# A change to a kernel

A Trainium2 kernel in raw Bass. Each change is traced through the code before it is run; then its result is given, and at the end why.

## The inputs

From the reference program:

~~~python
D_MODEL = 2048
BATCH = 1
SEQ = 512
DEPTH = 1
DEC_BATCH = 8
DEC_SEQ = 1
PAST_LEN = 2048
PAGE_SIZE = 128
MIX_WIDTH = D_MODEL
ATTN_WIDTH = MIX_WIDTH // 2
N_ATTN_HEADS = 8
DV = ATTN_WIDTH // N_ATTN_HEADS
DK = DV // 2
D_INNER = MIX_WIDTH - ATTN_WIDTH
SSM_HEADDIM = 64
N_SSM_HEADS = D_INNER // SSM_HEADDIM
N_GROUPS = 2
HEADS_PER_GROUP = N_SSM_HEADS // N_GROUPS
D_STATE = 128
CONV_W = 4
CONV_DIM = D_INNER + 2 * N_GROUPS * D_STATE
CHUNK = 128
Q_BLOCK = 128
D_FF = 4 * D_MODEL
PLE_DIM = 256
D_PROJ = 3 * ATTN_WIDTH + D_INNER + CONV_DIM + N_SSM_HEADS
NORM_EPS = 1e-6
SUBLN_EPS = 1e-5
kernel_name = "hymba_diffattn_ssd_step"
~~~

The reference program's inputs, by name, type and shape:

~~~text
x_prompt: float32 [1, 512, 2048]
x_sample: float32 [8, 1, 2048]
p_prompt: float32 [1, 1, 512, 256]
p_sample: float32 [1, 8, 1, 256]
cache_k: float32 [1, 160, 128, 8, 128]
cache_v: float32 [1, 160, 128, 8, 128]
page_table: int32 [8, 16]
state_ssm: float32 [1, 8, 16, 64, 128]
state_conv: float32 [1, 8, 3, 1536]
g_mix: float32 [1, 2048]
w_in: float32 [1, 2048, 5648]
lambda_q1: float32 [1, 64]
lambda_k1: float32 [1, 64]
lambda_q2: float32 [1, 64]
lambda_k2: float32 [1, 64]
w_subln: float32 [1, 128]
conv_w: float32 [1, 4, 1536]
conv_b: float32 [1, 1536]
dt_bias: float32 [1, 16]
a_log: float32 [1, 16]
d_skip: float32 [1, 16]
w_ssm_norm: float32 [1, 1024]
w_out: float32 [1, 2048, 2048]
g_ffn: float32 [1, 2048]
w_up: float32 [1, 2048, 8192]
w_down: float32 [1, 8192, 2048]
w_ple: float32 [1, 256, 2048]
w_ple_norm: float32 [1, 2048]
w_ple_gate: float32 [1, 2048, 2048]
g_final: float32 [2048]
~~~

## The kernel

This version passes the check below. Parts that the changes do not touch are left out, as marked.

~~~python
from contextlib import ExitStack
import concourse.bass as bass
from concourse import mybir
F32 = mybir.dt.float32
F32R = mybir.dt.float32r
I32 = mybir.dt.int32
ALU = mybir.AluOpType
ACT = mybir.ActivationFunctionType
AX = mybir.AxisListType.X
P = 128
D_MODEL = 2048
KT = D_MODEL // P
SEQ = 512
NB = 8
T = SEQ + NB
# ... lines 16 to 18 left out
PAGES = PAST // P
POOL = NB * PAGES + NB * PAGES // 4
AW = 1024
# ... lines 22 to 29 left out
CONV_DIM = 1536
CW = 4
CT = CONV_DIM // P
D_PROJ = 3 * AW + 1024 + CONV_DIM + NSH
# ... lines 34 to 43 left out
TZ = 16
TY = 8
JOBS = CT + 8
# ... lines 47 to 58 left out
def at(c, k, i):
    return c if i is None else i * k + c
class Chain:
    def __init__(self, eng, sem):
        self.eng, self.sem, self.n = eng, sem, 0
# ... lines 64 to 67 left out
def build(nc, d, d_out):
    ctx = ExitStack()
    with ctx:
        base = (nc.sbuf_base + 31) // 32 * 32
        sizes = [("RAW", 8192), ("WH", 8192), ("WL", 8192), ("UH", 33280), ("UL", 33280),
                 ("PJ", PT * T * 4), ("XX", 37504), ("CC", 9216)]
# ... lines 74 to 77 left out
        def sb(name, shape, dt, where, delta=0):
            return nc.alloc_sbuf_tensor_at(name, [P] + shape, dt, offset=off[where] + delta)[:]
        raw = sb("raw", [2, 1024], F32, "RAW")
# ... lines 81 to 84 left out
        pj = sb("pj", [PT, T], F32, "PJ")
# ... lines 86 to 99 left out
        gcol = const("gcol", [G_CB + CT])
        cwcol = const("cwcol", [CW * CT])
        cst = const("cst", [CT, NB * 3])
        dtt = const("dtt", [T])
        lamc = const("lamc", [4, DK])
        lams = const("lams", [8])
        epsc = const("epsc", [2])
        ssx = const("ssx", [8])
        hcol = const("hcol", [4])
        rowm = const("rowm", [NB])
        nmx = const("nmx", [3, 2])
        sums = const("sums", [3, 2])
        ptab = const("ptab", [NB * PAGES], I32)
        rsum = const("rsum", [3, 2])
        halfs = const("halfs", [2])
        xt = sb("xt", [QB, D_MODEL], F32, "PJ")
        xs = sb("xs", [D_MODEL], F32, "PJ", 32768)
        junk = sb("junk", [D_MODEL], F32, "XX")
        junk2 = sb("junk2", [D_MODEL], F32, "XX", 25088)
        rdiag = sb("rdiag", [QB, P], F32, "XX", 8192)
        grow = sb("grow", [P], F32, "XX", 16384)
        cwrow = sb("cwrow", [P], F32, "XX", 16896)
        cstrow = sb("cstrow", [CONV_DIM], F32, "XX", 17408)
        kpage = sb("kpage", [4, AW], F32, "XX")
        sc = sb("sc", [NB, PAGES + 1, 16], F32, "XX", 16384)
        qbc = sb("qbc", [2, AW], F32, "XX", 25088)
# ... lines 126 to 132 stand in the diff
        vtok = sb("vtok", [QB, AW], F32, "UH", 16384)
        kstok = sb("kstok", [AW], F32, "UH", 36864)
        vstok = sb("vstok", [AW], F32, "UH", 40960)
        xbtok = sb("xbtok", [CONV_DIM], F32, "UH", 45056)
        dist = sb("dist", [896], F32, "UH", 51200)
        alibi = sb("alibi", [896], F32, "UH", 54784)
        wd = sb("wd", [NB, PAGES + 1, NH], F32, "UH", 58368)
        dbias = sb("dbias", [PAGES, 16], F32, "XX", 25088)
        dmx = sb("dmx", [P], F32, "XX", 26112)
        ddiag = sb("ddiag", [P], F32, "XX", 26624)
        drc = sb("drc", [P], F32, "XX", 27136)
        ddist = sb("ddist", [PAGES], F32, "XX", 27648)
        dm1 = sb("dm1", [1], F32, "XX", 27712)
        qk = sb("qk", [NH, NB], F32, "XX", 33280)
        sn = sb("sn", [16], F32, "XX", 37440)
        bcc = sb("bcc", [2, NB, NS], F32, "UH", 16384)
        acsh = sb("acsh", [SEQ], F32R, "UH", 28672)
        acsl = sb("acsl", [SEQ], F32R, "UH", 30720)
        bcj = sb("bcj", [NS], F32, "UH", 24576)
        stt = sb("stt", [2, NB, NS], F32, "XX", 16384)
        bx = sb("bx", [NB, NS], F32, "XX", 24576)
        tmp = sb("tmp", [2, T], F32, "XX", 28672)
        acs = sb("acs", [SEQ], F32, "XX", 32832)
# ... lines 156 to 160 left out
            t = sb(name, shape, F32, "XX", mpos[0])
# ... lines 162 to 183 left out
        xd = sb("xd", [QB, AW], F32, "UH", 32768)
        xdd = sb("xdd", [QB, AW], F32, "XX")
        sall = sb("sall", [QB, AW], F32, "UH")
# ... lines 187 to 195 left out
        oacc = sb("oacc", [AW], F32, "WL", 4096)
# ... lines 197 to 201 left out
        cs4 = sb("cs4", [CT, NB, 3], F32, "UH", 43168)
        csr = sb("csr", [CT, NB], F32, "UH", 44320)
        hT = pj[:, 0:KT, :]
        eT = pj[:, KT:2 * KT, :]
        xt3 = sb("xt3", [QB, D_MODEL], F32, "PJ", KT * T * 4)
        xs3 = sb("xs3", [D_MODEL], F32, "PJ", 2 * KT * T * 4)
        yt = sb("yt", [QB, D_MODEL], F32, "PJ", KT * T * 4)
        ys = sb("ys", [D_MODEL], F32, "PJ", 2 * KT * T * 4)
        hh = sb("hh", [2, 4, T], F32R, "PJ", KT * T * 4)
        hl = sb("hl", [2, 4, T], F32R, "PJ", (KT + 8) * T * 4)
# ... lines 212 to 220 left out
        q_scr = nc.dram_tensor("q_scr", (NB, AW), F32, kind="Internal").ap()
# ... lines 222 to 225 left out
        def sem(name):
            names[name] = ctx.enter_context(nc.semaphore(name))
            return names[name]
        raw_landed = [sem("raw_landed0"), sem("raw_landed1")]
        hi_ready, lo_ready, w_used = sem("hi_ready"), sem("lo_ready"), sem("w_used")
        group_free = sem("group_free")
        dve_step, act_step, pool_step = sem("dve_step"), sem("act_step"), sem("pool_step")
        s_x = sem("x_landed")
        s_xs, s_small, s_rest = sem("xs_landed"), sem("gains_landed"), sem("small_rest_landed")
        s_const, s_gt, s_gc = sem("consts_ready"), sem("gain_turned"), sem("gain_copied")
        s_sq, s_ss, s_rt = sem("squares_of_vector"), sem("squares_summed"), sem("rstd_by_token")
        s_rb, s_rd = sem("rstd_spread"), sem("rstd_copied")
        s_xT, s_uh, s_ul = sem("x_turned"), sem("u_hi"), sem("u_lo")
        s_xsT, s_us = sem("xs_turned"), sem("us_done")
        s_qt, s_qtc, s_qscr, s_qbc = sem("q_turned"), sem("q_rows"), sem("q_stored"), sem("q_spread")
        s_pt = sem("page_table_landed")
        s_kp = [sem(f"k_landed{i}") for i in range(4)]
        s_km, s_kr = sem("k_multiplied"), sem("k_reduced")
        s_zst, s_zout = sem("z_staged"), sem("z_stored")
        s_kt, s_vt, s_kto, s_vto = sem("k_turned"), sem("v_turned"), sem("k_rows"), sem("v_rows")
        s_rt3 = sem("rows_turned")
        s_kso, s_vso = sem("ks_rows"), sem("vs_xb_rows")
        s_out = sem("outputs_stored")
        s_kst_out = sem("k_prompt_stored")
# ... lines 250 to 256 stand in the diff
        s_lam, s_lame = sem("lam_products"), sem("lam_exp")
        a_s, a_b, a_nm, a_e = sem("scores"), sem("biased"), sem("neg_max"), sem("exp_done")
        a_rs, a_e1, a_w, a_t = sem("inv_sum"), sem("second_scaled"), sem("weights"), sem("w_turned")
        a_wt, a_o, a_oc = sem("w_turned_copied"), sem("attn_out"), sem("attn_out_copied")
        n_q, n_s, n_rt, n_o = sem("head_sq"), sem("head_sum"), sem("head_root"), sem("head_normed")
        c_dv, c_de = sem("conv_dec_sum"), sem("conv_dec_sigmoid")
        c_i, c_v, c_e, c_m = sem("conv_first"), sem("conv_sum"), sem("sigmoid_ready"), sem("conv_act")
        d_v, d_s = sem("dt_vector_steps"), sem("dt_scalar_steps")
        e_t, e_c, e_dx = sem("turned_steps"), sem("copied_steps"), sem("decay_exp_states")
        e_xt, e_xd, e_xdd = sem("x_rows_turned"), sem("x_rows"), sem("x_rows_decayed")
        e_bc, e_cb, e_cbc = sem("b_rows"), sem("cb_product"), sem("cb_copied")
        e_st, e_sm, e_sc = sem("states"), sem("state_decayed"), sem("state_ready")
        f_a, f_d, f_e, f_c = sem("acs_spread"), sem("seg"), sem("seg_exp"), sem("acs_exp")
        f_m, f_cm, f_y, f_yc = sem("mask_product"), sem("c_decayed"), sem("y_product"), sem("y_ready")
        f_cv = sem("c_decayed_odd")
        f_ft, f_fc = sem("final_turned"), sem("final_copied")
        g_bc, g_bs, g_bb = sem("bc_rows"), sem("bc_stored"), sem("bc_spread")
        g_xd = sem("x_dt")
        g_in = [sem("st_landed0"), sem("st_landed1")]
        g_c, g_r = sem("st_times_c"), sem("st_reduced")
        g_bd = sem("b_dot_c")
        u_in, u_n, u_out = sem("b_st_reloaded"), sem("st_new"), sem("st_stored")
        gated_at = lambda t: t + 1 if t < 4 else t + 2
# ... lines 280 to 286 stand in the diff
        h_pl = sem("p_lo")
        h_e, h_q, h_a = sem("h_ready"), sem("sq_ready"), sem("sq_added")
        h_s, h_rt = sem("norm_sum"), sem("norm_root")
        m_t, m_q, m_l = sem("relu_scaled"), sem("hidden_hi"), sem("hidden_lo")
        p_e, p_q = sem("e_ready"), sem("first_half_squared")
        x_i, x_m = sem("e_rstd_ready"), sem("e_scaled")
        x_e, x_r, x_h = sem("gate_sigmoid"), sem("gate_times_e"), sem("h_final")
        y_g, y_s, y_t, y_c = sem("gfin_landed"), sem("y_rstd"), sem("y_turned"), sem("y_copied_act")
        y_p, y_d = sem("y_gained_pool"), sem("y_copied_dve")
        Y_BANKS = (4, 5, 6, 7, 1, 2, 3)
        def y_quarter(u):
            q, r_ = u // 4, u % 4
            n = P if q < QB else NB
            dst = yt[:, q] if q < QB else ys[0:NB]
            c0, c1 = r_ * 512, (r_ + 1) * 512
            return ps[0:n, Y_BANKS[u % 7], :], dst[:, c0:c1], ssx[0:n, q:q + 1], gfin[0:n, c0:c1]
        y_out = sem("y_stored")
        block = ctx.enter_context(nc.Block())
        UN = NH * QB
        def wcols(w, row, col, rows=512, cols=256):
            return w[bass.ds(row, rows), bass.ds(col, cols)].rearrange("(k p) n -> p k n", p=P)
        w_in, w_out, w_up, w_down = d["w_in"][0], d["w_out"][0], d["w_up"][0], d["w_down"][0]
        w_ple, w_gate = d["w_ple"][0], d["w_ple_gate"][0]
# ... lines 310 to 318 left out
        def _(sp):
# ... lines 320 to 322 left out
            def load(src, c, per=0, i=None, elems=1024, k=4):
                sp.wait_ge(lo_ready, at(c + 1, per, i))
                dst = raw[:, c % 2, 0:elems].rearrange("p (k n) -> p k n", k=k)
                sp.dma_start(dst, src).then_inc(raw_landed[c % 2], 16)
            def load_in(c, i=None, per=8):
                g, k = c // 4, c % 4
                load(wcols(w_in, 512 * k, at(256 * g, 64 * per, i)), c, per, i)
            def pages(c, i):
                for pg in range(2 * c, 2 * c + 2):
                    idx = sp.value_load(ptab[0:1, bass.ds(at(pg, 32, i), 1)], min_val=0, max_val=POOL - 1)
                    sp.wait_ge(s_kr, at(pg + 1, 32, i))
                    sp.dma_start(kpage[:, pg % 4, :], d["cache_k"][0][bass.ds(idx, 1)]
                                 .rearrange("o t h d -> (o t) (h d)")).then_inc(s_kp[pg % 4], 16)
            def spread_q(b, i):
                if b:
                    sp.wait_ge(s_km, at(16 * (b - 1) + 1, 32, i))
                sp.dma_start(qbc[:, b % 2], q_scr[bass.ds(at(b, 2, i), 1), :].to_broadcast([P, AW]))\
                    .then_inc(s_qbc, 16)
            sp.dma_start(ptab[0:1, :], d["page_table"].rearrange("b g -> (b g)").unsqueeze(0)).then_inc(s_pt, 16)
# ... lines 342 to 344 left out
            with sp.Fori(0, 2) as i:
                for j in range(8):
                    load_in(4 + j, i)
            sp.wait_ge(s_qscr, 16)
            spread_q(0, None)
            pages(0, None)
            with sp.Fori(0, 3) as i:
                for j in range(16):
                    if j % 8 == 4:
                        spread_q(j // 8 + 1, i)
                    pages(j + 1, i)
                    load_in(20 + j, i, 16)
            for j in range(48, 64):
                if j == 52:
                    spread_q(7, None)
                if j < 63:
                    pages(j + 1, None)
                load_in(20 + j)
            for c in range(84, SL_DT):
                load_in(c)
            for c in range(2):
                sp.wait_ge(lo_ready, SL_DT + c + 1)
                sp.dma_start(raw[:, c % 2, :].rearrange("p (k n) -> p k n", k=8)[:, :, 0:NSH],
                             wcols(w_in, 1024 * c, D_PROJ - NSH, 1024, NSH)).then_inc(raw_landed[c % 2], 16)
# ... lines 369 to 393 stand in the diff
            sp.dma_start(d_out["k_sample"][0, :, 0].rearrange("b h d -> b (h d)"), kstok[0:NB, :])\
                .then_inc(s_out, 16)
            sp.wait_ge(s_vso, 1)
            sp.dma_start(d_out["v_sample"][0, :, 0].rearrange("b h d -> b (h d)"), vstok[0:NB, :])\
                .then_inc(s_out, 16)
            sp.wait_ge(s_vso, 3)
# ... lines 400 to 419 stand in the diff
            sp.dma_start(d_out["ssm_prompt"][0, 0].rearrange("(t h) p n -> (h p) t n", h=2), fst)\
                .then_inc(s_out, 16)
            for t in range(6):
                sp.wait_ge(g_c, t + 1)
                sp.dma_start(stt[:, t % 2], src[(t + 2) * P:(t + 3) * P]).then_inc(g_in[t % 2], 16)
            sp.wait_ge(g_r, 8)
            sp.dma_start(ptok, d["p_prompt"][0, 0].rearrange("(q p) n -> p q n", p=P)).then_inc(h_p, 16)
            sp.dma_start(pstok[0:NB, :], d["p_sample"][0, :, 0]).then_inc(h_p, 16)
            sp.wait_ge(z_s, 2)
            sp.wait_ge(f_yc, 8)
            sp.wait_ge(z_q, dec_squared_at[1])
            for q in range(QB):
                sp.dma_start(xt3[:, q, :], d["x_prompt"][0, q * P:(q + 1) * P, :]).then_inc(h_x, 16)
            sp.dma_start(xs3[0:NB, :], d["x_sample"][:, 0, :]).then_inc(h_x, 16)
            with sp.Fori(0, 7) as i:
                for j in range(4):
                    load_out(SL_OUT + 4 + j, i)
            def load_up(n, chunk, per_c, per_n, i):
                for j in range(8):
                    g, k = j // 4, j % 4
                    load(wcols(w_up, 512 * k, at(512 * chunk + 256 * g, 512 * per_c, i)), n + j, per_n, i)
            def load_down(n, chunk, per_c, per_n, i):
                for j in range(8):
                    load(wcols(w_down, at(512 * chunk, 512 * per_c, i), 256 * j), n + j, per_n, i)
# ... lines 444 to 455 left out
            with sp.Fori(0, 8) as i:
                for j in range(4):
                    load(wcols(w_gate, 512 * j, at(0, 256, i)), SL_GATE + j, 4, i)
# ... lines 459 to 472 left out
        def _(act):
            A = act.activation
            chain = Chain(act, act_step)
            act.sem_inc(s_zout, 16)
# ... lines 477 to 482 left out
            act.dma_start(grow[G_CB:G_CB + CT], vec("conv_b")).then_inc(s_small, 16)
            act.dma_start(cwrow[0:CW * CT], d["conv_w"][0].rearrange("j (t p) -> (j t) p", p=P))\
# ... lines 485 to 492 left out
            def hi(c, per=0, i=None, elems=1024):
                act.wait_ge(raw_landed[c % 2], at(16 * (c // 2 + 1), 8 * per, i))
                act.wait_ge(w_used, at(c + 1, per, i))
# ... lines 496 to 521 left out
            for c in range(4, 90):
# ... lines 523 to 532 left out
                if c in (53, 57, 61, 65):
                    m = (c - 53) // 4
                    act.wait_ge(s_zst, m + 1)
                    act.dma_start(z_scr[2 * m:2 * m + 2].rearrange("t p n -> p t n"), zst).then_inc(s_zout, 16)
# ... lines 537 to 577 left out
            def a_tap(j):
# ... lines 579 to 583 left out
                A(yb[:, j % 4, 0:SEQ], pj[:, TX + j, 0:SEQ], ACT.Identity,
                  bias=gcol[:, G_CB + j:G_CB + j + 1],
                  scale=cwcol[:, 3 * CT + j:3 * CT + j + 1]).then_inc(c_i, 1)
            def a_sigmoid(j):
                if j >= 4:
                    act.wait_ge(c_m, j - 3)
                if j < CT:
                    if j == 0:
                        act.wait_ge(s_nv, 1)
                        act.wait_ge(s_out, 16 * 6)
                    act.wait_ge(c_v, j + 1)
                    A(eb[:, j % 4, 0:SEQ], yb[:, j % 4, 0:SEQ], ACT.Sigmoid).then_inc(c_e, 1)
                else:
                    if j == CT:
                        act.wait_ge(z_in, 16)
                    A(eb[:, j % 4], pj[:, TZ + j - CT, :], ACT.Sigmoid).then_inc(c_e, 1)
# ... lines 600 to 602 left out
            for s in range(UN + 7):
# ... lines 604 to 615 left out
                if 8 <= s < UN + 4 and s % QB == 2:
                    head_root(s // QB - 2)
                if s == 7:
                    act.wait_ge(d_v, 1)
                    A(sp5[1][0:NSH], sp5[1][0:NSH], ACT.Exp, scale=-1.0).then_inc(d_s, 1)
                    A(hcol[0:NSH, 2:3], hcol[0:NSH, 1:2], ACT.Exp).then_inc(d_s, 1)
                if s == 9:
                    act.wait_ge(d_v, 2)
                    A(sp5[3][0:NSH], sp5[2][0:NSH], ACT.Ln).then_inc(d_s, 1)
                if s == 31:
                    act.wait_ge(e_t, 3)
                    act.wait_ge(s_dor, 2)
                    A(decb, ps[:, 7, 256:320].rearrange("p (h c) -> p h c", c=QB), ACT.Exp).then_inc(e_dx, 1)
                if s == 32:
                    act.wait_ge(e_c, 4)
                    A(dsk, dsk, ACT.Exp).then_inc(e_dx, 1)
                if s == 37:
                    for g in range(2):
                        act.wait_ge(e_t, g + 4)
                        A(btok[:, :, g, :], ps[:, 6 + g, :].rearrange("p (c n) -> p c n", c=QB), ACT.Copy)\
                            .then_inc(e_bc, 1)
                if s == 15:
                    act.wait_ge(d_v, 3)
# ... lines 639 to 647 stand in the diff
            act.wait_ge(e_t, 6)
            A(bcrow[0:NB], ps[0:NB, 6, :].rearrange("p (k n) -> p k n", k=4), ACT.Copy).then_inc(g_bc, 1)
            act.wait_ge(g_bc, 1)
            act.dma_start(bc_scr, bcrow[0:NB]).then_inc(g_bs, 16)
            act.wait_ge(s_dor, 2)
            A(hq8.rearrange("p (h b) -> p h b", b=NB), pj[:, TQ:TQ + NH, SEQ:T], ACT.Square)\
                .then_inc(n_q, 1)
# ... lines 655 to 661 stand in the diff
                act.dma_start(bcc[:, k], bc_scr[:, 2 + k].unsqueeze(0).to_broadcast([P, NB, NS]))\
                    .then_inc(g_bb, 16)
            act.wait_ge(g_bd, 2)
            act.dma_start(bd_scr, bcr[0:NB]).then_inc(g_bs, 16)
            act.wait_ge(g_bs, 32)
            act.dma_start(bcd, bd_scr.unsqueeze(0).to_broadcast([P, NB, 2])).then_inc(g_bb, 16)
            act.wait_ge(f_ft, 1)
            A(fst, ps[:, 0:2, :].rearrange("p b (t n) -> p (b t) n", n=NS), ACT.Copy).then_inc(f_fc, 1)
            def gated_square(t):
                act.wait_ge(z_y, gated_at(t))
                A(pj[:, TZ + t, 0:SEQ], pj[:, TY + t, 0:SEQ], ACT.Square).then_inc(z_q, 1)
            def dec_square(g):
                act.wait_ge(z_y, dec_gated_at[g])
                A(pj[:, TZ + 4 * g:TZ + 4 * g + 4, SEQ:T], pj[:, TY + 4 * g:TY + 4 * g + 4, SEQ:T],
                  ACT.Square).then_inc(z_q, 1)
            def gated_root(g):
                act.wait_ge(z_s, g + 1)
                A(halves(tmp[:, g]), ps[:, 2 * g:2 * g + 2, 0:HALF], ACT.Sqrt, bias=epsc[:, 0:1],
                  scale=1.0 / 512).then_inc(z_rt, 1)
            for h in range(NSH):
                act.wait_ge(f_a, h + 1)
                act.wait_ge(f_d, h + 1)
# ... lines 684 to 711 left out
            def square(c, per, i):
                act.wait_ge(h_e, at(c + 1, per, i))
                act.wait_ge(h_a, at(c + 1, per, i))
                src = hT[:, bass.ds(at(2 * c, 2 * per, i), 2), :] if i is not None else hT[:, 2 * c:2 * c + 2, :]
# ... lines 716 to 737 left out
            def hidden(c, per, i, slot, m):
                act.wait_ge(m_t, at(2 * (c + 1), 2 * per, i))
                act.wait_ge(m_l, at(c + 1, per, i))
# ... lines 741 to 804 left out
            def gate(c):
# ... lines 806 to 809 left out
                act.sem_inc(group_free, 1)
# ... lines 811 to 835 left out
        def _(pool):
            step = Chain(pool, pool_step)
            pool.sem_inc(s_km, 1)
# ... lines 839 to 853 left out
            with pool.Fori(0, NB // 2) as i:
                for b in range(2):
                    pool.wait_ge(s_qbc, at(16 * (b + 1), 32, i))
                    for pg in range(PAGES * b, PAGES * (b + 1)):
                        s = pg % 4
                        pool.wait_ge(s_kp[s], at(16 * (pg // 4 + 1), 8 * PAGES, i))
# ... lines 860 to 890 left out
            pool.wait_ge(c_m, JOBS)
# ... lines 892 to 912 left out
            pool.sem_inc(h_a, 1)
            def add_squares(c, per, i, sq_=sq):
                pool.wait_ge(h_q, at(c + 1, per, i))
# ... lines 916 to 918 left out
                pool.wait_ge(h_a, at(c + 2, per, i))
            n0 = step.n
            with pool.Fori(0, 8) as i:
# ... lines 922 to 935 left out
                add_squares(8 + g, 0, None, (sq, tm)[g % 2])
            pool.wait_ge(h_rt, 2)
            step(pool.memset(acc, 0.0))
            n0 = step.n
            pool.wait_ge(x_i, 1)
            for c in range(8):
                if c == 0:
                    for e in range(2):
                        pool.tensor_tensor(eT[:, 2 * e:2 * e + 2, :], eT[:, 2 * e:2 * e + 2, :],
                                           rstd.unsqueeze(1).to_broadcast([P, 2, T]), ALU.mult).then_inc(x_m, 1)
                elif c < 7:
                    e = c + 1
                    pool.tensor_tensor(eT[:, 2 * e:2 * e + 2, :], eT[:, 2 * e:2 * e + 2, :],
                                       rstd.unsqueeze(1).to_broadcast([P, 2, T]), ALU.mult).then_inc(x_m, 1)
                step.n = n0 + c
                add_squares(16 + c, 0, None)
            step.n = n0 + 8
            pool.wait_ge(y_g, 16)
            for q in range(QB + 1):
                pool.wait_ge(y_c, q + 1)
                _, dst, _, gain = y_quarter(4 * q)
                pool.tensor_tensor(dst, dst, gain, ALU.mult).then_inc(y_p, 1)
# ... lines 958 to 964 stand in the diff
            pe.wait_ge(s_small, 16 * 8)
            pe.transpose(ps[:, 0, 0:G_CB + CT], grow[0:G_CB + CT, :], ident[0:G_CB + CT, 0:G_CB + CT]).then_inc(s_gt, 1)
            pe.transpose(ps[:, 1, 0:48], cwrow[0:48, :], ident[0:48, 0:48]).then_inc(s_gt, 1)
            for t in range(CT):
                last = pe.transpose(ps[:, 2, 24 * t:24 * t + 24], cstrow[0:24, t * P:(t + 1) * P],
                                    ident[0:24, 0:24])
            last.then_inc(s_gt, 1)
            pe.wait_ge(s_xs, 16)
            for k in range(KT):
                last = pe.transpose(ps[:, 3, 8 * k:8 * k + 8], xs[0:NB, k * P:(k + 1) * P],
                                    ident[0:NB, 0:NB])
            last.then_inc(s_xsT, 1)
            pe.wait_ge(s_x, 16 * QB)
            def turn_x(k):
                if k >= 4:
                    pe.wait_ge(s_ul, k - 3)
                for q in range(QB):
                    last = pe.transpose(ps[:, 4 + k % 4, q * P:(q + 1) * P], xt[:, q, k * P:(k + 1) * P], ident)
                last.then_inc(s_xT, 1)
            for k in range(8):
                turn_x(k)
            pe.wait_ge(s_gc, 4)
            pe.wait_ge(s_us, 1)
            def slab(c, per, i, kts, ms, first, last, bank, kstep, mstep=P):
                pe.wait_ge(lo_ready, at(c + 3, per, i))
# ... lines 990 to 1005 left out
            def group(n, g, per_n, per_g, i):
                pe.wait_ge(group_free, at(g + 1, per_g, i))
# ... lines 1008 to 1055 left out
                mm(ps[:, 0, 0:P], ones, ddiag, start=True, stop=True).then_inc(s_dp, 1)
            for g in range(5, 8):
                group(4 * g, g, 0, 0, None)
            group_with(8, {2: new_scores})
            pe.wait_ge(s_sn, 3)
            for g in range(9, 20):
                group(4 * g, g, 0, 0, None)
            group_with(20, {2: max_turned})
            pe.wait_ge(s_dv, 2)
            group_with(21, {0: max_spread})
            pe.wait_ge(s_dv, 3)
            pe.wait_ge(group_free, G_DT + 1)
            for j in range(2):
                slab(SL_DT + j, 0, None, [(k, uh[:, 8 * j + k], ul[:, 8 * j + k]) for k in range(8)], 1,
                     j == 0, j == 1, GB[G_DT % 2], P)
                if j == 0:
                    pe.wait_ge(s_dv, 4)
                    mm(ps[:, 2, 0:P], ones, dmx, start=True, stop=True).then_inc(s_dp, 1)
            pe.wait_ge(group_free, G_OUT + 2)
            for base_t, b in ((TV, 6), (TK, 4)):
                for t in range(NH):
                    last = pe.transpose(ps[0:NB, b + t // 4, t % 4 * P:(t % 4 + 1) * P],
                                        pj[:, base_t + t, SEQ:T], ident)
# ... lines 1079 to 1090 stand in the diff
            for t in range(2 * NH):
                base_t, out = (TK, s_kt) if t < NH else (TV, s_vt)
                if 4 <= t < NH + 4:
                    pe.wait_ge(s_kto, t - 3)
                elif t >= NH + 4:
                    pe.wait_ge(s_vto, t - NH - 3)
                for q in range(QB):
                    last = pe.transpose(ps[:, t % 4, q * P:(q + 1) * P], pj[:, base_t + t % NH, q * P:(q + 1) * P],
                                        ident)
                last.then_inc(out, 1)
                if t == 3:
                    pe.wait_ge(s_kso, 1)
                    for k in range(8):
                        last = pe.transpose(ps[0:NB + 3, 4 + k // 4, k % 4 * P:(k % 4 + 1) * P],
                                            pj[:, TX + k, SEQ - 3:T], ident)
                    last.then_inc(s_rt3, 1)
                if t == 5:
                    pe.wait_ge(s_wz, 1)
                    for f in range(2):
                        for j in range(4):
                            last = mm(ps[32 * j:32 * j + 32, 6 + f, :], wnew[0:NB, 32 * j:32 * j + 32],
                                      vstok[0:NB, f * 512:(f + 1) * 512], start=True, stop=False,
                                      tile_position=(0, 32 * j))
                    last.then_inc(s_nv, 1)
                    page_values(0)
                if t == 6:
                    pe.wait_ge(s_vso, 2)
                    for k in range(8, CT):
# ... lines 1119 to 1265 left out
            def gated_sum(t):
                pe.wait_ge(z_q, squared_at[t])
                b = 2 * (t // 4)
                for f in range(2):
                    hi_c = min((f + 1) * HALF, SEQ)
                    mm(ps[:, b + f, 0:hi_c - f * HALF], ones, pj[:, TZ + t, f * HALF:hi_c],
                       start=(t % 4 == 0), stop=(t % 4 == 3))
            def dec_sum(g):
                pe.wait_ge(z_q, dec_squared_at[g])
                for t in range(4 * g, 4 * g + 4):
                    last = mm(ps[:, 2 * g + 1, SEQ - HALF:HALF], ones, pj[:, TZ + t, SEQ:T],
# ... lines 1277 to 1350 left out
            def down(n, g, per_n, per_g, i, slot, c, per_c):
                pe.wait_ge(m_l, at(2 * c + 3, 2 * per_c, i))
                for j in range(8):
                    pe.wait_ge(group_free, at(g + j + 1, per_g, i))
# ... lines 1355 to 1413 left out
        def _(dve):
            tt, stt_, ts = dve.tensor_tensor, dve.scalar_tensor_tensor, dve.tensor_scalar
            link = Chain(dve, dve_step)
            dve.sem_inc(lo_ready, 2)
            dve.sem_inc(s_kr, 4)
            def lo(c, per=0, i=None, elems=1024):
                dve.wait_ge(hi_ready, at(c + 1, per, i))
# ... lines 1421 to 1423 left out
            dve.tensor_copy(gcol, ps[:, 0, 0:G_CB + CT]).then_inc(s_gc, 1)
            dve.tensor_copy(cwcol, ps[:, 1, 0:48]).then_inc(s_gc, 1)
            dve.tensor_copy(cst, ps[:, 2, 0:288].rearrange("p (t n) -> p t n", t=CT)).then_inc(s_gc, 1)
# ... lines 1427 to 1502 left out
            for c in range(88):
# ... lines 1504 to 1523 left out
                if c % 4 == 3:
# ... lines 1525 to 1529 left out
                    elif g < 16:
                        dve.wait_ge(s_zout, 16 * (g - 11))
# ... lines 1532 to 1535 left out
                        dve.sem_inc(group_free, 1)
# ... lines 1537 to 1549 left out
            def biased(u):
                h, q = u // QB, u % QB
                n = (q + 1) * P
                if q == 0:
                    link(ts(alibi, dist, SLOPES[h] / SCALE, None, ALU.mult))
                if u >= 3:
                    dve.wait_ge(a_t, u - 2)
                x0 = 384 - q * P
                for c in range(2):
                    dve.wait_ge(a_s, 2 * u + c + 1)
                    dve.tensor_tensor_reduce(se[:, u % 3, c, 0:n], ps[:, (2 * u + c) % 3, 0:n],
                                             alibi[:, x0:x0 + n], 1.0, LOW, ALU.add, ALU.max,
                                             nmx[:, u % 3, c:c + 1]).then_inc(a_b, 1)
                dve.wait_ge(a_b, 2 * u + 2)
                ts(nmx[:, u % 3, :], nmx[:, u % 3, :], -SCALE, None, ALU.mult).then_inc(a_nm, 1)
            def inverse(u):
                dve.wait_ge(a_e, 2 * u + 2)
                link(dve.reciprocal(rsum[:, u % 3, :], sums[:, u % 3, :]))
                ts(rsum[:, u % 3, 1:2], rsum[:, u % 3, 1:2], lams[:, 3:4], None, ALU.mult).then_inc(a_rs, 1)
            def weights(u):
                n = (u % QB + 1) * P
                dve.wait_ge(a_e1, u + 1)
                stt_(se[:, u % 3, 0, 0:n], se[:, u % 3, 0, 0:n], rsum[:, u % 3, 0:1], se[:, u % 3, 1, 0:n],
# ... lines 1573 to 1579 stand in the diff
            dve.tensor_copy(wnew[0:NB].rearrange("p (j e h) -> p j e h", j=4, h=NH)[:, :, 0:2],
                            wd[0:NB, :, PAGES, :].rearrange("p (j e) h -> p j e h", e=2)).then_inc(s_wz, 1)
            for n in range(5):
                place(n)
            dve.wait_ge(s_dc, 12)
            def taps(j):
                dve.wait_ge(c_i, j + 1)
                for k in (2, 1, 0):
                    back = 3 - k
                    y_ = yb[:, j % 4, back:SEQ]
                    ins = stt_(y_, pj[:, TX + j, 0:SEQ - back], cwcol[:, k * CT + j:k * CT + j + 1], y_,
                               ALU.mult, ALU.add)
                    if k:
                        link(ins)
                    else:
                        ins.then_inc(c_v, 1)
            def silu(j):
                dve.wait_ge(c_e, j + 1)
                n = SEQ if j < CT else T
                e_ = eb[:, j % 4, 0:n]
                if j < CT:
                    tt(pj[:, TX + j, 0:SEQ], yb[:, j % 4, 0:SEQ], e_, ALU.mult).then_inc(c_m, 1)
                else:
                    z_ = pj[:, TZ + j - CT, :]
                    tt(z_, z_, e_, ALU.mult).then_inc(c_m, 1)
            def head_norm(h, o_, q_):
                dve.wait_ge(n_rt, h + 1)
                link(dve.reciprocal(q_, q_))
                if h == NH:
                    q_ = q_.rearrange("p (h b) -> p h b", b=NB)
                stt_(o_, o_, gcol[:, G_SUB:G_SUB + 1], q_, ALU.mult, ALU.mult).then_inc(n_o, 1)
            X, E, U, L, M = [v[0:NSH] for v in sp5]
            def dt_step(k):
                if k == 0:
                    link(ts(X, dtt[0:NSH], hcol[0:NSH, 0:1], None, ALU.add))
                    stt_(E, X, -1.0, X, ALU.mult, ALU.max).then_inc(d_v, 1)
                elif k == 1:
                    dve.wait_ge(d_s, 2)
                    ts(U, E, 1.0, None, ALU.add).then_inc(d_v, 1)
                elif k == 2:
                    dve.wait_ge(d_s, 3)
                    link(ts(U, U, -1.0, None, ALU.add))
                    link(ts(M, U, 0.0, None, ALU.is_equal))
                    link(tt(U, U, M, ALU.add))
                    link(tt(L, L, M, ALU.add))
                elif k == 3:
                    link(dve.reciprocal(U, U))
                    link(tt(L, L, U, ALU.mult))
                    link(tt(L, L, E, ALU.mult))
                elif k == 4:
                    link(stt_(dtt[0:NSH], X, 0.0, L, ALU.max, ALU.add))
                    link(ts(hcol[0:NSH, 2:3], hcol[0:NSH, 2:3], -1.0, None, ALU.mult))
                    ts(M, dtt[0:NSH], hcol[0:NSH, 2:3], None, ALU.mult).then_inc(d_v, 1)
                else:
                    dve.wait_ge(d_v, 3)
                    link(dve.memset(U, 1.0))
                    for c in range(QB):
                        link(dve.tensor_tensor_scan(acs[0:NSH, c * P:(c + 1) * P], U[:, c * P:(c + 1) * P],
                                                    M[:, c * P:(c + 1) * P], 0.0, ALU.mult, ALU.add))
                    link(dve.tensor_copy(ecat[0:NSH, NB:2 * NB], dtt[0:NSH, SEQ:T]))
# ... lines 1640 to 1657 left out
                tt(xdt, pj[:, CX:CX + 8, SEQ:T], ecol[:, :, NB:2 * NB], ALU.mult).then_inc(g_xd, 1)
            cw = cwcol.rearrange("p (j t) -> p t j", t=CT)
            xnew = pj[:, TX:TX + CT, SEQ:T]
            for s in range(UN + 7):
                if s < UN:
                    biased(s)
                if 1 <= s <= UN:
                    inverse(s - 1)
                if 2 <= s < UN + 2:
                    weights(s - 2)
                if s + 5 < 4 * NB:
                    place(s + 5)
                if s == 3:
                    dve.wait_ge(s_out, 16 * 6)
                    dve.wait_ge(s_nv, 1)
                    link(tt(cs4, cst.rearrange("p t (b j) -> p t b j", j=3),
                            cw[:, :, 0:3].unsqueeze(2).to_broadcast([P, CT, NB, 3]), ALU.mult))
                    link(dve.tensor_reduce(csr, cs4, AX, ALU.add))
                    link(tt(csr, csr, gcol[:, G_CB:G_CB + CT].unsqueeze(2).to_broadcast([P, CT, NB]), ALU.add))
                    link(tt(xnew, xnew, cw[:, :, 3:4].to_broadcast([P, CT, NB]), ALU.mult))
                    tt(xnew, xnew, csr, ALU.add).then_inc(c_dv, 1)
                if s == 5:
                    dve.wait_ge(c_de, 1)
# ... lines 1681 to 1693 stand in the diff
                    dve.wait_ge(s_dos, 1)
                    dve.wait_ge(e_t, 3)
                    dve.tensor_copy(pj[:, TQ:TQ + NH, SEQ:T],
                                    ps[:, 7, 0:64].rearrange("p (h b) -> p h b", h=NH)).then_inc(s_dor, 1)
                if s == 31:
                    columns()
                if 33 <= s < 37:
                    for t in (2 * (s - 33), 2 * (s - 33) + 1):
                        x_rows(t)
                if 8 <= s < UN + 4 and s % QB == 3:
                    h = s // QB - 2
                    head_norm(h, pj[:, TQ + h, 0:SEQ], hq)
            for g in range(2):
                dve.wait_ge(e_cb, g + 1)
                dve.tensor_copy(cbt[:, g], ps[:, 3 + g, :].rearrange("p (c n) -> p c n", c=QB)).then_inc(e_cbc, 1)
            dve.wait_ge(a_o, NH)
            link(dve.tensor_copy(selr[0:NSH], ident[0:NSH, 0:NSH]))
            link(dve.tensor_copy(acsh[0:NSH], acs[0:NSH]))
            tt(acsl[0:NSH], acs[0:NSH], acsh[0:NSH].bitcast(F32), ALU.subtract).then_inc(e_c, 1)
            for c in range(QB):
                for g in range(2):
                    src = ps[:, 2 * (c % 2) + g, :]
                    dst = sall[:, c, g * 512:(g + 1) * 512]
# ... lines 1717 to 1729 left out
            for s in range(10):
# ... lines 1731 to 1756 left out
                if s >= 2:
# ... lines 1758 to 1763 left out
                    tt(y_, y_, pj[:, TZ + t, 0:SEQ], ALU.mult).then_inc(z_y, 1)
                if s in (5, 9):
# ... lines 1766 to 1776 left out
                    tt(pj[:, TY + 4 * g:TY + 4 * g + 4, SEQ:T], ysd[:, r],
                       pj[:, TZ + 4 * g:TZ + 4 * g + 4, SEQ:T], ALU.mult).then_inc(z_y, 1)
# ... lines 1779 to 1808 left out
            for g in range(8):
# ... lines 1810 to 1818 left out
                dve.sem_inc(group_free, 1)
            for k in range(12, KT):
                u_lo(k)
            dve.sem_inc(m_l, 1)
            def relu(n, g, c, per_n, per_c, i):
                dve.wait_ge(w_used, at(n, per_n, i))
# ... lines 1825 to 1827 left out
                dve.wait_ge(m_t, at(2 * c + 2, 2 * per_c, i))
                dve.sem_inc(group_free, 1)
            def hidden_lo(c, per_c, i, slot, m):
                dve.wait_ge(m_q, at(c + 1, per_c, i))
# ... lines 1832 to 1843 left out
            def down_add(n, g, j, per_n, i):
                dve.wait_ge(w_used, at(n + j + 1, per_n, i))
# ... lines 1846 to 1874 left out
            for g in range(8):
# ... lines 1876 to 1888 left out
                dve.sem_inc(group_free, 1)
            lo(SL_GATE + 2)
            lo(SL_GATE + 3)
            dve.sem_inc(x_h, 1)
# ... lines 1893 to 1922 left out
INPUTS = ["x_prompt", "x_sample", "p_prompt", "p_sample", "cache_k", "cache_v", "page_table", "state_ssm",
# ... lines 1924 to 1946 left out
~~~

## The check

Each version is built for the chip and then run in the instruction-level simulator with its race detector on. The run must end, and the outputs must be finite and agree with the reference within bounds. A version can fail by a data race, a semaphore race, a deadlock, NaN or inf, wrong values, a read of memory that it has not written, or a refusal by the build. The simulator fills memory that was never written with NaN and refuses most reads of bytes that still belong to an earlier tile.

## Change 1, to the kernel above

~~~diff
--- before.py
+++ after.py
@@ -126,7 +126,10 @@
         zst = sb("zst", [2, T], F32, "XX", 33280)
         qtok1 = sb("qtok1", [AW], F32, "XX", 33280)
         xsg = sb("xsg", [KT, NB], F32, "XX", 24576)
-        vpage = [sb("vpage0", [4, AW], F32, "XX"), sb("vpage1", [4, AW], F32, "RAW")]
+        vpage = [sb("vpage0", [4, AW], F32, "XX"), sb("vpage1", [4, AW], F32, "RAW"),
+                 sb("vpage2", [4, AW], F32, "PJ", TZ * T * 4)]
+        V_SET = [0, 1, 0, 1] + [(n - 2) % 3 for n in range(4, 28)] + [0, 1, 0, 1]
+        V_TURN = [V_SET[:n].count(V_SET[n]) for n in range(4 * NB)]
         se = sb("se", [3, 2, SEQ], F32, "XX", 20480)
         ktok = sb("ktok", [QB, AW], F32, "UH")
         wt = sb("wt", [2, QB, SEQ], F32, "UH")
@@ -250,7 +253,7 @@
         s_sn = sem("new_score_steps")
         s_dc = sem("dist_ready")
         s_dv, s_dp, s_dex = sem("dec_vector_steps"), sem("dec_tensor_steps"), sem("dec_exp")
-        s_vp = [sem(f"v_landed{i}") for i in range(2)]
+        s_vp = [sem(f"v_landed{i}") for i in range(3)]
         s_vu, s_wz = sem("v_used"), sem("page_weights_placed")
         s_nv = sem("new_values_added")
         s_dos, s_dor = sem("dec_out_selected"), sem("dec_out_copied")
@@ -280,7 +283,7 @@
         dec_gated_at = (5, 10)
         squared_at = (1, 2, 3, 4, 6, 8, 9, 10)
         dec_squared_at = (5, 7)
-        z_in, g_y, z_y = sem("z_landed"), sem("dec_y_ready"), sem("gated")
+        z_in, z_y = sem("z_landed"), sem("gated")
         z_q, z_s, z_rt, z_o, z_h, z_l = (sem("gated_sq"), sem("gated_sum"), sem("gated_rms"),
                                         sem("gated_norm"), sem("mix_hi"), sem("mix_lo"))
         h_x, h_p, h_pt, h_pc = sem("x3_landed"), sem("p_landed"), sem("p_turned"), sem("p_hi")
@@ -369,25 +372,25 @@
             def load_out(c, i=None):
                 g, k = (c - SL_OUT) // 4, (c - SL_OUT) % 4
                 load(wcols(w_out, 512 * k, at(256 * g, 256, i)), c, 4, i)
-            def value_pages(u, i):
+            def value_pages(u, used, i):
                 for j in range(4):
-                    idx = sp.value_load(ptab[0:1, bass.ds(at(32 * j + u, 4, i), 1)], min_val=0,
+                    idx = sp.value_load(ptab[0:1, bass.ds(at(32 * j + u, 3, i), 1)], min_val=0,
                                         max_val=POOL - 1)
-                    if j == 0:
-                        sp.wait_ge(s_vu, at(u + 1, 4, i))
-                    sp.dma_start(vpage[u % 2][:, j, :], d["cache_v"][0][bass.ds(idx, 1)]
-                                 .rearrange("o t h d -> (o t) (h d)")).then_inc(s_vp[u % 2], 16)
+                    if j == 0 and used is not None:
+                        sp.wait_ge(s_vu, at(used, 3, i))
+                    sp.dma_start(vpage[V_SET[u]][:, j, :], d["cache_v"][0][bass.ds(idx, 1)]
+                                 .rearrange("o t h d -> (o t) (h d)")).then_inc(s_vp[V_SET[u]], 16)
             sp.wait_ge(s_kr, 4 + NB * PAGES)
-            value_pages(0, None)
+            value_pages(0, None, None)
             sp.wait_ge(w_used, SL_OUT + 2)
-            value_pages(1, None)
-            value_pages(2, None)
+            value_pages(1, None, None)
+            value_pages(2, 1, None)
             sp.wait_ge(s_kto, NH)
             sp.dma_start(d_out["k_prompt"][0, 0].rearrange("(q p) h d -> p q (h d)", p=P), ktok)\
                 .then_inc(s_kst_out, 16)
-            for u in range(3, 5):
-                value_pages(u, None)
+            value_pages(3, 2, None)
             sp.wait_ge(s_vto, NH)
+            value_pages(4, None, None)
             sp.dma_start(d_out["v_prompt"][0, 0].rearrange("(q p) h d -> p q (h d)", p=P), vtok)\
                 .then_inc(s_out, 16)
             sp.wait_ge(s_kso, 1)
@@ -400,20 +403,22 @@
             sp.dma_start(d_out["conv_prompt"][0, 0], xbtok[0:3, :]).then_inc(s_out, 16)
             sp.dma_start(d_out["conv_sample"][0, :, 2], xbtok[3:11, :]).then_inc(s_out, 16)
             sp.dma_start(d_out["conv_sample"][0, :, 0:2], d["state_conv"][0, :, 1:3]).then_inc(s_out, 16)
-            for u in range(5, 7):
-                value_pages(u, None)
+            value_pages(5, 3, None)
+            value_pages(6, 4, None)
+            with sp.Fori(0, 7) as i:
+                for u in range(7, 10):
+                    value_pages(u, u - 2, i)
+            sp.wait_ge(s_vu, 26)
             sp.wait_ge(s_zout, 16 * 5)
             sp.dma_start(pj[:, TZ:TZ + 8, :], z_scr.rearrange("t p n -> p t n")).then_inc(z_in, 16)
-            value_pages(7, None)
-            with sp.Fori(0, NB - 2) as i:
-                for u in range(8, 12):
-                    value_pages(u, i)
+            for u in range(28, 32):
+                value_pages(u, u - 1, None)
             src = d["state_ssm"][0].rearrange("b h p n -> (h p) b n")
             sp.wait_ge(a_t, UN)
             sp.wait_ge(n_o, NH - 1)
             for t in range(2):
                 sp.dma_start(stt[:, t], src[t * P:(t + 1) * P]).then_inc(g_in[t], 16)
-            sp.wait_ge(s_vu, 2 + 4 * NB)
+            sp.wait_ge(s_vu, 4 * NB)
             for c in range(SL_OUT, SL_OUT + 4):
                 load_out(c)
             sp.wait_ge(f_fc, 1)
@@ -639,9 +644,12 @@
                     A(ecat[0:NSH, 0:NB], sp5[4][0:NSH, SEQ:T], ACT.Exp).then_inc(d_s, 1)
                 if 3 <= s < CT + 3:
                     a_tap(s - 3)
-                if s % 2 == 0 and 6 <= s < JOBS + 6:
+                if s % 2 == 0 and 6 <= s < CT + 6:
                     a_sigmoid(s - 6)
                     a_sigmoid(s - 5)
+                if s % 2 == 0 and 24 <= s < 32:
+                    a_sigmoid(CT + s - 24)
+                    a_sigmoid(CT + s - 23)
                 if s == 4:
                     act.wait_ge(c_dv, 1)
                     A(csr, pj[:, TX:TX + CT, SEQ:T], ACT.Sigmoid).then_inc(c_de, 1)
@@ -655,7 +663,7 @@
             head_root(NH - 1, hq7, bank=6)
             head_root(NH, hq8, 7, 64)
             act.wait_ge(g_bs, 16)
-            act.wait_ge(s_vu, 4 * NB + 2)
+            act.wait_ge(s_vu, 4 * NB)
             hi(SL_OUT)
             hi(SL_OUT + 1)
             for k in range(2):
@@ -958,7 +966,6 @@
         @block.tensor
         def _(pe):
             pe.sem_inc(w_used, 2)
-            pe.sem_inc(s_vu, 2)
             pe.sem_inc(group_free, 2)
             mm = pe.matmul
             pe.wait_ge(s_const, 4)
@@ -1079,12 +1086,12 @@
                 last.then_inc(s_rt3, 1)
             def page_values(n):
                 pe.wait_ge(s_wz, n + 2)
-                pe.wait_ge(s_vp[n % 2], 64 * (n // 2 + 1))
+                pe.wait_ge(s_vp[V_SET[n]], 64 * (V_TURN[n] + 1))
                 w0 = 8 - 8 * (n // PAGES)
                 for f in range(2):
                     for j in range(4):
                         last = mm(ps[32 * j:32 * j + 32, 6 + f, :], zpad[:, n % 2, j, w0:w0 + 32],
-                                  vpage[n % 2][:, j, f * 512:(f + 1) * 512],
+                                  vpage[V_SET[n]][:, j, f * 512:(f + 1) * 512],
                                   start=False, stop=(n == 4 * NB - 1))
                 last.then_inc(s_vu, 1)
             pe.wait_ge(s_vso, 1)
@@ -1573,7 +1580,7 @@
                      ALU.mult, ALU.add).then_inc(a_w, 1)
             def place(n):
                 if n >= 2:
-                    dve.wait_ge(s_vu, 2 + n - 1)
+                    dve.wait_ge(s_vu, n - 1)
                 dve.tensor_copy(zpad[:, n % 2, :, 8:16], wd[:, n // PAGES:NB:2, n % PAGES, :]).then_inc(s_wz, 1)
             link(dve.memset(zpad, 0.0))
             link(dve.memset(wnew[0:NB], 0.0))
@@ -1681,13 +1688,16 @@
                     link(tt(xnew, xnew, csr, ALU.mult))
                 if 4 <= s < CT + 4:
                     taps(s - 4)
-                if s % 2 and 7 <= s < JOBS + 7:
+                if s % 2 and 7 <= s < CT + 7:
                     silu(s - 7)
                     silu(s - 6)
+                if s % 2 and 25 <= s < 33:
+                    silu(CT + s - 25)
+                    silu(CT + s - 24)
                 if s in (6, 8, 10, 12, 13, 15):
                     dt_step((6, 8, 10, 12, 13, 15).index(s))
                 if s == 28:
-                    dve.wait_ge(s_vu, 2 + 4 * NB)
+                    dve.wait_ge(s_vu, 4 * NB)
                     dve.tensor_copy(oacc.rearrange("p (f n) -> p f n", f=2), ps[:, 6:8, :])\
                         .then_inc(s_dor, 1)
                 if s == 31:
~~~

### Trace

1. The diff, hunk by hunk.
 - `vpage` gains a third buffer at PJ+`TZ * T * 4`; the lists `V_SET` and `V_TURN` appear.
 - `s_vp` has three semaphores; `g_y` is dropped.
 - `value_pages` takes `used`. The SP order of page loads, the `v_prompt` store and `z_in` changes; final waits become `4 * NB`.
 - On ACT, the z sigmoids move from s=18..24 to s=24..30, and one `s_vu` wait changes.
 - On PE, the `s_vu` pre-increment of 2 goes, and `page_values` indexes by `V_SET`/`V_TURN`.
 - On DVE, `place` and the `oacc` wait change, and the z `silu` calls move to s=25..31.

2. Buffer and space. T=520, so `vpage2` starts at byte 16*2080 = 33280 of PJ and is 4*1024*4 = 16384 bytes long. Tiles TZ..TZ+7 cover 16640 bytes, so it stays inside the slot that `z_in` later fills. There is no SBUF growth. The semaphore count is one added, one removed. No printed line uses `g_y`; `y_g` is a different name.

3. Which load may overwrite which page? `V_SET` is 0,1,0,1 for n=0..3, then n=4→2, 5→0, 6→1, 7→2, ..., 25→2, 26→0, 27→1, then 28→0, 29→1, 30→0, 31→1. With no pre-increment, `page_values(m)` leaves `s_vu` at m+1.
 - Load 2 replaces 0 and waits 1; load 3 replaces 1 and waits 2; load 5 replaces 2 and waits 3; load 6 replaces 3 and waits 4. Each is exact.
 - The loop `value_pages(u, u - 2, i)`: first trip, u=7 replaces 4 and waits 5. Middle trip i=3: 16 replaces 13 and waits 14. Last trip i=6: 25, 26, 27 replace 22, 23, 24 and wait 23, 24, 25. Sets 2,0,1 repeat with period 3, so static `V_SET[u]` is right, and `at(32 * j + u, 3, i)` advances the page by 3.
 - Tail `u - 1`: 28 replaces 26 and waits 27; 29 replaces 27 and waits 28; 30 replaces 28 and waits 29; 31 replaces 29 and waits 30.
 All 32 loads are issued once.

4. Landing counts. Each load adds 4*16 = 64 to its set's semaphore, and `page_values` waits `64 * (V_TURN[n] + 1)`. For n=28, set 0 was used by 0, 2, 5, 8, ..., 26, which is ten, so the wait is 704. Could a later load help meet that wait, as the Trainium skill's DMA page warns for a shared semaphore? The next set-0 load waits for `s_vu` past the consumer, and that consumer waited for the full count. One load per set is in flight, so no.

5. First write of `vpage2`. What was in those bytes? Before this change `z_in` already writes TZ..TZ+7 ahead of load 7, so keys, queries and conv tiles cannot live there; z is spilled to `z_scr` because something earlier occupies it, most plausibly the v tiles at TV (its value is left out). `value_pages(4, None, None)` has no `s_vu` wait but stands after `sp.wait_ge(s_vto, NH)`. The row copies follow the last v transposes. Sample transposes of `pj[:, base_t + t, SEQ:T]` precede them on PE, and the tensor engine page states that matmuls complete in program order. Those reads are over.

6. Is `vpage2` dead when `z_in` writes it? Its last user is n=25, and `sp.wait_ge(s_vu, 26)` stands ahead. The increment sits on that batch's last matmul, so all eight matmuls have read. Ordered.

7. Does moving load 4 behind `s_vto` make a cycle? PE runs v transposes at t=8..15 and `page_values(0)` at t=5. If `page_values(4)` ran before t=15, PE would wait for load 4, and load 4 for the copies of t=15. The calls after t=6 are left out. The printed bounds: DVE does `place(0..4)` before the attention loop, and `place(4)` needs only `page_values(2)`; at s=0, `place(5)` needs `page_values(3)`. At s=28 DVE expects all 32, which fits a `page_values` near s+3 or s+4 per attention step. Nothing printed forces call 4 into the transposes. Load 3 still precedes `s_vto` and waits `s_vu` of 2, the equivalent of the former 4 with the offset 2.

8. Offsets on DVE, ACT and SP. `place(n)` waits n-1, meaning `page_values(n-2)` is done, which is the previous user of `zpad[:, n % 2]`. The former 2+n-1 meant the same. The final waits, 2+32 before, are 32 now in SP, ACT and DVE. Every printed `s_vu` wait is moved.

9. Does the late `z_in` deadlock ACT? At s=24, `a_sigmoid(12)` waits `z_in`, which needs `s_vu` of 26. DVE at s=22 itself waits 26 in `place(27)`, so PE must reach `page_values(25)` by about step 22, where ACT's steps below 24 suffice. Load 25 waits only `s_vu` 23. `z_out` reaching 80 comes from the projection phase. The loads 28..31 after `z_in` wait 27..30, and DVE needs 32 only at s=28. No circle appears in the printed lines.

10. The job coverage. Conv sigmoids: s=6..16 even give j=0..11; z: s=24,26,28,30 give 12..19. DVE: s=7..17 odd give 0..11, and 25..31 odd give 12..19. `c_m` still reaches 20 in order. The `eb` ring wait `c_m >= j - 3` holds: j=12 needs 9, long met. Sigmoid at s=30 for j=19 needs 16, which `silu(15)` gives at DVE s=27.

11. Does a longer-lived `eb` collide with tiles written near s=31? Its offset is left out. ACT's `decb` at s=31 waits `s_dor` 2, whose second increment is in DVE's step after `silu(18)` and `silu(19)` at s=31, so DVE's in-order queue covers it. `columns()` follows on the same DVE step. `x_rows` starts at s=33. The Pool phase waits `c_m` JOBS. If Pool produces `s_dos` behind that wait, DVE meets it only after its own twentieth `c_m`, so no cycle arises there either.

12. Forecast. No fault follows from the printed lines. The riskiest access is the load of page set 4 into PJ and its reuse by `z_in`; `sp.wait_ge(s_vto, NH)` and `sp.wait_ge(s_vu, 26)` close the two ends. What remains is the left-out placing of `page_values` calls (a deadlock if call 4 came before the last v transpose) and left-out overlays of `eb`. The version is expected to pass.

Verdict before the run: it passes the check (chance of passing: 83 in 100).

### Result

The version failed with a data race.

~~~text
RaceCondition: Single-core race (core 0)
WRITE(sp0_156) without proper synchronization with prior op READ(zst_85) that updates z_stored to 80, but this WRITE only waited on z_stored >= 64. The prior op is SDMA packets on HWDGE queue of Activation (qActDynamicHW) engines 0,1,2,3,4,5,6,7,8,9,10,11,12,13,14,15 (#19 on engine 0).
Prior Instruction I-3475 : ACT DMACopy wait:S[z_staged]>=4 out=[dt.float32@z_scr_set+399360:[[520, 128], [66560, 2], [1, 520]]] in=[dt.float32@zst_85_set:[[1040, 128], [520, 2], [1, 520]]] queue=qActDynamicHW mode=Copy oob_is_err=True cce_op=AluOpType.bypass single_packet=False ant_dge_precooked=True  update:S[z_stored]+=16
Current Instruction I-28705 : DVE TensorScalarPtr out=[dt.float32@sp0_156_set:[[520, 16], [1, 520]]] in=[dt.float32@dtt_62_set:[[520, 16], [1, 520]], dt.float32@hcol_67_set:[[4, 16], [1, 1]]] op0=AluOpType.add reverse0=False op1=AluOpType.bypass reverse1=False apply_transpose=False is_tensor_scalar_addr=False is_scalar_tensor_tensor=False is_tensor_tensor_scan=False negate_second_output=False  update:S[dve_step]++1
~~~

## Trying a fix

The fourth store from `zst` raises `z_stored` to 80; DVE's `dt_step(0)` writes `sp0` over those XX bytes at s=6, ordered only behind 64, from `16 * (g - 11)` at g=15. Before the change, SP waited for `16 * 5` before load 7. Load 7 released `page_values(7)`, whose `s_vu` increment released `place(9)` at DVE's s=4, so the store's read was ordered before s=6. The change put that wait behind the loop that loads pages 7 to 27, breaking the chain. A repair must order the store's end before the overlay's first write. Moving the SP wait before the loop restores the whole former edge, also for any left-out overlay released through `c_v`; a wait beside `dt_step(0)` would cover only writes after it. `z_in` still follows the wait.

~~~diff
--- before.py
+++ after.py
@@ -406,9 +406,9 @@
             value_pages(5, 3, None)
             value_pages(6, 4, None)
+            sp.wait_ge(s_zout, 16 * 5)
             with sp.Fori(0, 7) as i:
                 for u in range(7, 10):
                     value_pages(u, u - 2, i)
             sp.wait_ge(s_vu, 26)
-            sp.wait_ge(s_zout, 16 * 5)
             sp.dma_start(pj[:, TZ:TZ + 8, :], z_scr.rearrange("t p n -> p t n")).then_inc(z_in, 16)
             for u in range(28, 32):
~~~

Load 7 now follows `z_stored` 80. `page_values(7)` waits for 128 on set 2, which needs load 7, and `place(9)` waits for `s_vu` 8 before DVE reaches `dt_step(0)`. The stores belong to the projection phase, so the earlier wait should close no cycle. No count or space changes. The remaining risk is a second fault hidden by the first: a left-out tile over `eb`, now used until s=31, or the left-out placing of `page_values`. Chance of passing: 82 in 100.

The patched version passed the check.

The pass confirms that SP's wait for 80 before load 7 orders the last `zst` read before DVE's later writes; the patched version was not run on a chip. It cures the race, and only moves a wait. It gives up the freedom of loads 7 to 27 to be issued before the stores end. The three page sets and the late `z_in` stay. A `dve.wait_ge(s_zout, 16 * 5)` in `dt_step(0)` would order the reported write too, but any left-out tile over `zst` that is written without waiting for that step would stay uncovered. The offset of `sp0` stands in left-out lines; that it lies over `zst` is known from the message.

## Why change 1 failed

The deciding rule is in the Trainium skill's DMA page: only the full completion count shows that a DMA has ended. Before the change no printed DVE wait asked for that count; by `dt_step(0)`, DVE had it through SP's page loads. The missing order is real, but the store is issued far earlier, in projection; whether a chip would ever overwrite unread bytes is not run.

The trace in hindsight. Step 9 went wrong. It says "`z_out` reaching 80 comes from the projection phase" and treats the `s_zout` wait (its real name) only as a question of liveness. It did not ask which engine had inherited order from that wait at its old place before load 7. Step 1 noted that `z_in` moves, yet no step listed later writers of `zst`.

Step 11 checked one overlay, `eb`, and skipped the tiles over `zst`. Printed sizes showed the danger: `zst` fills XX 33280 to 37440, and `acs` fills 32832 to 34880. `dt_step(5)` writes `acs` at s=15, where `place(20)` needs only load 18, well before load 28. That pair lacks order in the same way (the run stopped at the earlier write), and the moved SP wait covers it too.

The counts of steps 3, 4 and 10 hold on recount. Step 5's guess about which tiles forced the spill was not established by the printed lines. Step 12's "No fault follows from the printed lines" is false: the overlap of `zst` and `acs` and the moved `s_zout` wait are all printed, and the riskiest access was the reuse of `zst`, not the load of page set 4.

To carry over. When a change moves a semaphore wait behind other loads on one queue, list which engines took their order from it through those loads, and check each tile that later reuses the bytes of the DMA it waited for.
